# A change to a kernel

A Trainium2 kernel in raw Bass. Each change is traced through the code before it is run; then its result is given, and at the end why.

## The inputs

From the reference program:

~~~python
D_MODEL = 1024
BATCH = 1
SEQ = 1024
DEPTH = 1
DEC_BATCH = 8
DEC_SEQ = 1
PAST_LEN = 1024
PAGE_SIZE = 128
NSA_HEADS = 8
NSA_KV_HEADS = 2
NSA_GROUP = NSA_HEADS // NSA_KV_HEADS
HEAD_DIM = 64
CMP_BLOCK = 32
SEL_BLOCK = 64
TOP_N = 16
WINDOW = 512
N_KV_SLOTS = 4
QBLK = 64
SCALE = HEAD_DIM ** -0.5
NSA_WIDTH = NSA_HEADS * HEAD_DIM
KV_WIDTH = NSA_KV_HEADS * HEAD_DIM
HG_HEADS = 4
HG_DIM = 128
HG_WIDTH = HG_HEADS * HG_DIM
HG_CHUNK = 64
HG_SCALE = HG_DIM ** -0.5
REL_BUCKETS = 32
REL_MAX_DIST = 128
D_FF = 2816
CONV_W = 3
EPS = 1e-6
SPLITS = (NSA_WIDTH, 6 * KV_WIDTH, 3 * NSA_HEADS, HG_WIDTH, HG_WIDTH, HG_WIDTH, HG_WIDTH, 2 * D_MODEL)
SPLIT_IDX = tuple(int(v) for v in np.cumsum(SPLITS)[:-1])
C_IN = sum(SPLITS)
kernel_name = 'nsa_hgrn2_convffn_hybrid_step'
~~~

The reference program's inputs, by name, type and shape:

~~~text
x_prompt: float32 [1, 1024, 1024]
x_sample: float32 [8, 1, 1024]
cache_kv: float32 [1, 80, 128, 4, 2, 64]
page_table: int32 [8, 8]
state_kv_win: float32 [1, 8, 512, 2, 2, 64]
state_hgrn: float32 [1, 8, 4, 128, 128]
state_conv: float32 [1, 8, 2, 2816]
rel_table: float32 [32, 8]
hg_lb_logits: float32 [2, 512]
norm1_g: float32 [1, 1024]
w_in: float32 [1, 1024, 5400]
q_norm_g: float32 [1, 64]
k_norm_g: float32 [1, 3, 64]
phi_k_w1: float32 [1, 32, 64, 64]
phi_k_w2: float32 [1, 64, 64]
phi_v_w1: float32 [1, 32, 64, 64]
phi_v_w2: float32 [1, 64, 64]
hg_norm_g: float32 [1, 128]
w_nsa_out: float32 [1, 512, 1024]
w_hg_out: float32 [1, 512, 1024]
w_o: float32 [1, 1024, 1024]
norm2_g: float32 [1, 1024]
w_gate: float32 [1, 1024, 2816]
w_up: float32 [1, 1024, 2816]
conv_w: float32 [1, 3, 2816]
conv_b: float32 [1, 2816]
w_down: float32 [1, 2816, 1024]
~~~

## The kernel

This version passes the check below. Parts that the changes do not touch are left out, as marked.

~~~python
import concourse.bass as bass
from concourse import mybir
F32 = mybir.dt.float32
FR = mybir.dt.float32r
I32 = mybir.dt.int32
ALU = mybir.AluOpType
ACT = mybir.ActivationFunctionType
AX = mybir.AxisListType.X
P = 128
D = 1024
KD = D // P
SEQ = 1024
NS = 8
NT = SEQ + NS
TC = NT // 3
NTT = 9
HEADS, GROUPS, HD = 8, 2, 64
R = HEADS // GROUPS
HG = 512
FF = 2816
KF = FF // P
# ... lines 22 to 25 left out
def rows(tt):
    return P if tt < 8 else NS
class Core:
    def __init__(self, nc):
        self.nc = nc
        self.base = 16512
        self.top = self.base + 212800
        self.psum = nc.alloc_psum_tensor("psum", [P, 8, 512], F32)
        self.n = 0
        self.open = []
        self.turns = nc.alloc_semaphore("sp_turns")
    def low(self, name, shape, dt=F32):
        size = 4
        for s in shape[1:]:
            size *= s
        size = (size + 31) // 32 * 32
        assert self.base + size <= self.top, (name, self.base + size - self.top)
        t = self.nc.alloc_sbuf_tensor_at(name, list(shape), dt, offset=self.base)
        self.base += size
        return t
# ... lines 46 to 52 left out
        return self.nc.alloc_sbuf_tensor_at(name, list(shape), dt, offset=self.top)
    def sem(self, name):
        self.n += 1
        s = self.nc.alloc_semaphore(f"{name}_{self.n}")
        self.open.append(s)
        return s
# ... lines 59 to 62 left out
def load_and_norm(c, io, tables, early):
# ... lines 64 to 75 left out
    sq, mv, iv, rt, scaled, raw_t, norm_t, raw_a, raw_v, hi, lo = (
# ... lines 77 to 81 left out
    with nc.Block() as block:
        @block.sync
        def _(sp):
            def load(tt):
                n = rows(tt)
                if tt >= 3:
                    sp.wait_ge(raw_t, 2 * (tt - 2))
                    sp.wait_ge(scaled, tt - 2)
                at = io["x_prompt"][0, tt * P:tt * P + n, :] if tt < 8 else io["x_sample"][:, 0, :]
                sp.dma_start(xs[0:n, tt % 3, :], at).then_inc(x_in[tt % 3], 16)
            for tt in range(NTT):
                load(tt)
            early(sp)
        @block.gpsimd
        def _(pool):
            tables.pool(pool)
            for tt in range(NTT):
                n = rows(tt)
                pool.wait_ge(raw_a, tt + 1)
                pool.wait_ge(raw_v, tt + 1)
                pool.dma_start(x_v[:, :, tt * P:tt * P + n], xt[:, tt % 3, :, 0:n]).then_inc(c.spill[tt % 3], 16)
# ... lines 103 to 165 left out
        def _(pe):
# ... lines 167 to 195 left out
            pe.wait_ge(raw_a, NTT)
            pe.wait_ge(raw_v, NTT)
            pe.wait_ge(lo, 2 * NTT)
            pe.transpose(c.psum[:, 4, 0:113], ctr[0:113, :], c.ident[0:113, 0:113]).then_inc(ct_t, 1)
    c.base = low0
def three_pass(pe, out, parts, first=True, last=True):
    n = len(parts)
    for k, (wh, wl, xh, xl) in enumerate(parts):
        pe.matmul(out, wh, xh, start=(first and k == 0), stop=False)
        pe.matmul(out, wh, xl, start=False, stop=False)
        mm = pe.matmul(out, wl, xh, start=False, stop=(last and k == n - 1))
    return mm
def wait_turn(c, sp, sem, value):
    sp.wait_ge(sem, value)
    sp.sem_inc(c.turns, 1)
FF_GROUPS = (6, 6, 6, 4)
def finish(c, io, x_at, o_at):
# ... lines 213 to 216 left out
    at_ = lambda name, shape, dt, offset: nc.alloc_sbuf_tensor_at(name, list(shape), dt, offset=offset)
    raw = c.low("t_raw", [P, 2, KD, P])
    wh = c.low("t_wh", [P, 2, KD, P], FR)
    wl = c.low("t_wl", [P, 2, KD, P], FR)
    m_at = c.base
    mh = c.low("mh", [P, KD, NT], FR)
    ml = c.low("ml", [P, KD, NT], FR)
    st = c.low("conv_state", [P, KF, 2 * NS])
    tail = c.low("gate_tail", [P, KF, 2 + NS])
    t_at = c.base
# ... lines 227 to 229 left out
    c.base = t_at
# ... lines 231 to 233 left out
    c.base = low0
    row = 4 * NT
    gate = at_("gate", [P, 2 + NT], F32, t_at)
    rs = at_("rs2", [P, NT], F32, t_at + 2 * row)
    x2 = c.x2 = at_("x2b", [P, KD, NT], F32, x_at)
    gh = at_("xgh", [P, KD, NT], FR, x_at + KD * row)
    gl = at_("xgl", [P, KD, NT], FR, o_at)
    hh = at_("hh", [P, 6, NT], FR, m_at)
# ... lines 242 to 247 stand in the diff
    r_in = [c.sem(f"tr_in{i}") for i in range(2)]
    hi, raw_free = c.sem("t_hi"), c.sem("t_raw_free")
    pair, sig, m_free, merged, m_hi, m_lo = (c.sem("m_" + x) for x in ("pair", "sig", "free", "merged", "hi", "lo"))
    g_hi, g_lo, squared, summed, ssum, ms, inv, root = (
        c.sem("g_" + x) for x in ("hi", "lo", "squared", "summed", "ssum", "ms", "inv", "root"))
    cv, act_done, act_scaled, hid_done, hh_done, h_ready, h_free, tail_d = (
# ... lines 254 to 259 stand in the diff
    hg_v = io["w_hg_out"][0].rearrange("(k p) n -> p k n", p=P)
    o_v = io["w_o"][0].rearrange("(k p) n -> p k n", p=P)
    x_v = c.xt_dram.rearrange("p (k t) -> p k t", k=KD)
    g_v = io["w_gate"][0].rearrange("(k p) n -> p k n", p=P)
    u_v = io["w_up"][0].rearrange("(k p) n -> p k n", p=P)
    d_v = io["w_down"][0].rearrange("(k p) n -> p k n", p=P)
    W0, W1, W2, CB = 16, 38, 60, 82
    starts = [sum(FF_GROUPS[:g]) for g in range(len(FF_GROUPS))]
# ... lines 268 to 275 stand in the diff
            rows16 = io["state_conv"][0].rearrange("s j n -> (s j) n")
            for u in range(NM):
                ch, g = divmod(u, 2)
                at = C_MG + g * D + ch * P
                if u >= 2:
                    sp.wait_ge(raw_free, u + 1)
                sp.dma_start(raw[:, g, :, :], w_v[:, :, at:at + P]).then_inc(w_in[g], 16)
                if u == 0:
# ... lines 284 to 286 left out
                if g == 0:
                    for x in range(GROUPS):
                        sp.dma_start(wy[x * HD:(x + 1) * HD, 0, :, :], n_v[x][:, :, ch * P:(ch + 1) * P]).then_inc(y_in[0], 16)
                else:
                    sp.dma_start(wy[:, 1, :, :], hg_v[:, :, ch * P:(ch + 1) * P]).then_inc(y_in[1], 16)
# ... lines 292 to 295 left out
                if u == 12:
                    sp.dma_start(io["conv_sample"][0, :, 0, :], io["state_conv"][0, :, 1, :]).then_inc(win, 16)
            def residual(w):
                if w < 2:
                    sp.wait_ge(m_lo, 3 * KD)
                else:
                    sp.wait_ge(bank_free[w % 2], w // 2 + 1)
                sp.dma_start(res[:, w % 2, :], x_v[:, w, :]).then_inc(r_in[w % 2], 16)
            for w in range(NO):
                u = U0 + w
                sp.wait_ge(raw_free, u + 1)
                sp.dma_start(raw[:, w % 2, :, :], o_v[:, :, w * P:(w + 1) * P]).then_inc(w_in[w % 2], 16)
                if w >= 1:
                    residual(w - 1)
            residual(NO - 1)
            def load(u, b, src, at, nk):
                at = sp.snap(at)
                turn = sp.snap(u + 1)
                wait_turn(c, sp, raw_free, turn)
                sp.dma_start(raw[:, b, 0:nk, :], src[:, :, bass.ds(at, P)]).then_inc(w_in[b], 16)
            for g, n in enumerate(FF_GROUPS):
# ... lines 317 to 326 stand in the diff
            act.preload_act_table(ACT.Sigmoid)
            def high(u):
                b = u % 2
                act.wait_ge(w_in[b], 16 * (u // 2 + 1))
                if u >= U0 + 2:
                    act.wait_ge(prod[b], u // 2 - BASE + 1)
                elif u >= 2:
                    act.wait_ge(pair, 3 * (u - 2) + 3)
                act.activation(wh[:, b, :, :], raw[:, b, :, :], ACT.Copy).then_inc(hi, 1)
            def merged_high(ch):
                for t in range(3):
                    n = 3 * ch + t
                    act.wait_ge(merged, n + 1)
                    act.activation(mh[:, ch, cols(t)], gm[:, 3 * (ch % 2) + t, :], ACT.Copy).then_inc(m_hi, 1)
# ... lines 341 to 352 left out
            act.preload_act_table(ACT.Sqrt)
            for w in range(NO):
                high(U0 + w + 1)
                act.wait_ge(bank_free[w % 2], w // 2 + 2)
                if w == 0:
                    act.activation(acc[:, :], x2[:, 0, :], ACT.Square).then_inc(squared, 1)
                else:
                    if w >= 2:
# ... lines 361 to 371 stand in the diff
                if first:
                    high_in_loop(units[g] + 2, 0, h0 + 1)
                    act.wait_ge(inv, 1)
                    act.activation(rs[:, :], acc[:, :], ACT.Sqrt).then_inc(root, 1)
                    act.preload_act_table(ACT.Silu)
                act.wait_ge(bank_free[0], i + (h0 + (2 - BASE)))
# ... lines 378 to 384 stand in the diff
                act.activation(hh[:, bass.ds(i, 1), :].rearrange("p a t -> p (a t)"), hid[:, :], ACT.Copy).then_inc(hh_done, 1)
# ... lines 386 to 393 stand in the diff
                    if not last:
                        high_in_loop(i * 2 + (units[g] + 2 * n + 2), 0, i + (h1 + 1))
# ... lines 396 to 405 stand in the diff
            dve.sem_inc(bank_free[0], 1)
            dve.sem_inc(bank_free[1], 1)
# ... lines 408 to 416 stand in the diff
                    dve.wait_ge(m_hi, n + 1)
                    dve.tensor_tensor(ml[:, ch, cols(t)], gm[:, 3 * (ch % 2) + t, :], mh[:, ch, cols(t)].bitcast(F32),
                                      ALU.subtract).then_inc(m_lo, 1)
            low(0, 0)
            for u in range(NM):
                ch, g = divmod(u, 2)
                low(u + 1, 1 - g)
                for t in range(3):
                    n = 3 * u + t
                    y = c.psum[:, 2 * (n % 4) + 1, 0:TC]
                    mine = gm[:, 3 * (ch % 2) + t, :]
                    dve.wait_ge(sig, n + 1)
                    if g == 0:
                        if ch >= 2:
                            dve.wait_ge(m_lo, 3 * (ch - 2) + t + 1)
                        dve.tensor_tensor(mine, sg[:, n % 4, :], y, ALU.mult).then_inc(m_free, 1)
                        if t == 0 and ch:
                            merged_low(ch - 1)
                    else:
                        dve.tensor_tensor(sg[:, n % 4, :], sg[:, n % 4, :], y, ALU.mult).then_inc(m_free, 1)
                        dve.wait_ge(m_free, n + 1)
                        dve.tensor_tensor(mine, mine, sg[:, n % 4, :], ALU.add).then_inc(merged, 1)
            merged_low(KD - 1)
            for w in range(NO):
                b = w % 2
                low(U0 + w + 1, 1 - b)
                dve.wait_ge(prod[b], w // 2 + 2)
                dve.wait_ge(r_in[b], 16 * (w // 2 + 1))
                dve.tensor_tensor(three(x2[:, w, :]), c.psum[:, 3 * b:3 * b + 3, 0:TC], three(res[:, b, :]), ALU.add).then_inc(bank_free[b], 1)
                if w:
                    dve.wait_ge(squared, w + 1)
                    if w >= 2:
                        dve.wait_ge(summed, w - 1)
                    dve.tensor_tensor(acc[:, :], acc[:, :], sq[:, :], ALU.add).then_inc(summed, 1)
                dve.wait_ge(g_hi, w + 1)
                dve.scalar_tensor_tensor(out=gl[:, w, :], in0=x2[:, w, :], scalar=c.ct[:, 8 + w:9 + w],
                                         in1=gh[:, w, :].bitcast(F32), op0=ALU.mult, op1=ALU.subtract).then_inc(g_lo, 1)
            def scale():
                for t in range(3):
                    dve.wait_ge(ssum, t + 1)
# ... lines 457 to 463 stand in the diff
                if first:
                    scale()
                    low(units[g] + 2, 0)
                    dve.memset(gate[:, 0:2], 0.0)
                    dve.wait_ge(root, 1)
                dve.wait_ge(prod[0], i + (h0 + (2 - BASE)))
                dve.wait_ge(cv, i * 6 + (6 * t0 + 6))
                if not first:
# ... lines 472 to 478 stand in the diff
                n0 = 6 * t0 + 6
                dve.tensor_scalar(act_c[:, 0:SEQ], gate[:, 0:SEQ], col(W0), col(CB), ALU.mult, ALU.add).then_inc(cv, 1)
                dve.tensor_scalar(act_c[:, SEQ:NT], srow[:, 0, :], col(W0), col(CB), ALU.mult, ALU.add).then_inc(cv, 1)
                dve.wait_ge(cv, i * 6 + (n0 + 1))
                dve.scalar_tensor_tensor(out=act_c[:, 0:SEQ], in0=gate[:, 1:SEQ + 1], scalar=col(W1), in1=act_c[:, 0:SEQ],
                                         op0=ALU.mult, op1=ALU.add).then_inc(cv, 1)
                dve.wait_ge(cv, i * 6 + (n0 + 2))
                dve.scalar_tensor_tensor(out=act_c[:, SEQ:NT], in0=srow[:, 1, :], scalar=col(W1), in1=act_c[:, SEQ:NT],
                                         op0=ALU.mult, op1=ALU.add).then_inc(cv, 1)
                dve.wait_ge(cv, i * 6 + (n0 + 3))
                dve.scalar_tensor_tensor(out=act_c[:, 0:SEQ], in0=gate[:, 2:SEQ + 2], scalar=col(W2), in1=act_c[:, 0:SEQ],
                                         op0=ALU.mult, op1=ALU.add).then_inc(cv, 1)
                dve.wait_ge(cv, i * 6 + (n0 + 4))
                dve.scalar_tensor_tensor(out=act_c[:, SEQ:NT], in0=gate[:, SEQ + 2:NT + 2], scalar=col(W2), in1=act_c[:, SEQ:NT],
                                         op0=ALU.mult, op1=ALU.add).then_inc(cv, 1)
# ... lines 494 to 496 left out
                dve.wait_ge(prod[1], i + (h0 + (2 - BASE)))
                dve.tensor_tensor(three(hid[:, :]), three(act_c[:, :]), c.psum[:, 3:6, 0:TC], ALU.mult).then_inc(hid_done, 1)
                dve.wait_ge(hid_done, i + (t0 + 1))
                dve.sem_inc(bank_free[1], 1)
                dve.wait_ge(hh_done, i + (t0 + 1))
                dve.tensor_tensor(hl[:, bass.ds(i, 1), :].rearrange("p a t -> p (a t)"), hid[:, :],
                                  hh[:, bass.ds(i, 1), :].rearrange("p a t -> p (a t)").bitcast(F32), ALU.subtract).then_inc(h_ready, 1)
            for g, n in enumerate(FF_GROUPS):
                if g:
# ... lines 506 to 513 stand in the diff
                        if not (last and b):
                            low(i * 2 + (units[g] + 2 * n + 1 + b), 1 - b)
                        dve.wait_ge(prod[b], i + (h1 + (2 - BASE)))
                        y = x2[:, bass.ds(i * 2 + b, 1), :].rearrange("p a (u t) -> p (a u) t", u=3)
                        dve.tensor_tensor(y, y, c.psum[:, 3 * b:3 * b + 3, 0:TC], ALU.add).then_inc(bank_free[b], 1)
# ... lines 519 to 528 stand in the diff
            pe.sem_inc(prod[1], 1)
            pe.wait_ge(st_in, 16)
            for k in range(KF):
                mm = pe.transpose(c.psum[:, 7, k * 16:(k + 1) * 16], state_rows[:, k * P:(k + 1) * P], c.ident[0:16, 0:16])
            mm.then_inc(st_t, 1)
            def weights(b):
                return lambda k: (wh[:, b, k, :], wl[:, b, k, :])
            for u in range(NM):
                ch, g = divmod(u, 2)
                pe.wait_ge(raw_free, u + 3)
                for t in range(3):
# ... lines 540 to 544 left out
                    three_pass(pe, c.psum[:, 2 * (n % 4), 0:TC],
                               [(wh[:, g, k, :], wl[:, g, k, :], c.xh[:, k, cols(t)], c.xl[:, k, cols(t)]) for k in range(KD)])
                    if t == 0:
                        pe.wait_ge(y_in[g], (32 if g == 0 else 16) * (ch + 1))
# ... lines 549 to 552 left out
            def by_channel(b, xh, xl, ready, each, between=None):
                for k in range(KD):
# ... lines 555 to 557 left out
                    for t in range(3):
                        mm = three_pass(pe, c.psum[:, 3 * b + t, 0:TC], [(wh[:, b, k, :], wl[:, b, k, :], xh[:, k, cols(t)], xl[:, k, cols(t)])],
                                        first=(k == 0), last=(k == KD - 1))
                mm.then_inc(prod[b], 1)
            def by_token(b, xh, xl):
                for t in range(3):
                    mm = three_pass(pe, c.psum[:, 3 * b + t, 0:TC],
                                    [(wh[:, b, k, :], wl[:, b, k, :], xh[:, k, cols(t)], xl[:, k, cols(t)]) for k in range(KD)])
                mm.then_inc(prod[b], 1)
            for w in range(NO):
                b = w % 2
                pe.wait_ge(raw_free, U0 + w + 3)
                pe.wait_ge(bank_free[b], w // 2 + 1)
# ... lines 571 to 582 left out
            def product(u, b, half, first=False):
                pe.wait_ge(raw_free, u + 3)
                pe.wait_ge(bank_free[b], half + (1 - BASE))
                if first:
# ... lines 587 to 589 left out
            def down(u, b, half, g, n):
                pe.wait_ge(raw_free, u + 3)
                pe.wait_ge(bank_free[b], half + (1 - BASE))
                for k in range(n):
                    pe.wait_ge(h_ready, starts[g] + k + 1)
                    for t in range(3):
                        mm = three_pass(pe, c.psum[:, 3 * b + t, 0:TC], [(wh[:, b, k, :], wl[:, b, k, :], hh[:, k, cols(t)], hl[:, k, cols(t)])],
                                        first=(k == 0), last=(k == n - 1))
                mm.then_inc(prod[b], 1)
            for g, n in enumerate(FF_GROUPS):
                h0 = units[g] // 2
                if g == 0:
                    product(units[0], 0, h0, True)
                    product(units[0] + 1, 1, h0)
# ... lines 604 to 671 stand in the diff
        raw = c.low("raw" + tag, [P, 3, 512])
    wh = c.low("wh" + tag, [P, KD, 512], FR)
    wl = c.low("wl" + tag, [P, KD, 512], FR)
    first = 0 if w_in is None else 3
    if w_in is None:
        w_in = [c.sem(f"w_in{i}{tag}") for i in range(3)]
    hi, lo, used = c.sem("w_hi" + tag), c.sem("w_lo" + tag), c.sem("w_used" + tag)
    z_done, z_free = c.sem("z_done" + tag), c.sem("z_free" + tag)
    w_v = io["w_in"][0].rearrange("(k p) n -> p k n", p=P)
    steps = [(j, tt) for j in range(len(tiles)) for tt in range(NTT)]
    with nc.Block() as block:
        @block.sync
        def _(sp):
            for j, pieces in enumerate(tiles):
                for k in range(KD):
                    q = j * KD + k
                    if q < first:
                        continue
                    if q >= 3:
                        sp.wait_ge(lo, q - 2)
                    at = 0
                    for c0, w in pieces:
                        sp.dma_start(raw[:, q % 3, at:at + w], w_v[:, k, c0:c0 + w]).then_inc(w_in[q % 3], 16)
                        at += w
            if sp_end:
                sp_end(sp)
        @block.gpsimd
        def _(pool):
            for n, (j, tt) in enumerate(steps):
                pool_tile(pool, n, j, tt)
            pool_end(pool)
        counts = [0, 0, 0]
        arrived = {}
        for j, pieces in enumerate(tiles):
# ... lines 706 to 709 left out
        def _(act):
            def high(j):
                w = sum(x for _, x in tiles[j])
                for k in range(KD):
                    q = j * KD + k
                    act.wait_ge(w_in[q % 3], arrived[q])
                    if j:
                        act.wait_ge(used, (j - 1) * KD + k + 1)
                    act.activation(wh[:, k, 0:w], raw[:, q % 3, 0:w], ACT.Copy).then_inc(hi, 1)
            high(0)
            for n, (j, tt) in enumerate(steps):
                if tt == NTT - 1 and j + 1 < len(tiles):
                    high(j + 1)
                act.wait_ge(z_done, n + 1)
                act_tile(act, n, j, tt, c.psum[0:rows(tt), n % 3, :])
            act_end(act)
        @block.vector
        def _(dve):
            def low(j):
                w = sum(x for _, x in tiles[j])
                for k in range(KD):
                    q = j * KD + k
                    dve.wait_ge(hi, q + 1)
                    dve.tensor_tensor(wl[:, k, 0:w], raw[:, q % 3, 0:w], wh[:, k, 0:w].bitcast(F32), ALU.subtract).then_inc(lo, 1)
            low(0)
            for n, (j, tt) in enumerate(steps):
                if tt == NTT - 1 and j + 1 < len(tiles):
                    low(j + 1)
                dve_tile(dve, n, j, tt, c.psum[0:rows(tt), n % 3, :], z_free)
        @block.tensor
        def _(pe):
            for n, (j, tt) in enumerate(steps):
# ... lines 742 to 747 left out
                for k in range(KD):
                    if tt == 0:
                        pe.wait_ge(lo, j * KD + k + 1)
                    mm = three_pass(pe, out, [(c.xh[:, k, tok], c.xl[:, k, tok], wh[:, k, 0:w], wl[:, k, 0:w])],
                                    first=(k == 0), last=(k == KD - 1))
# ... lines 753 to 761 left out
def first_weights(c, io, spare):
    after, c.base = c.base, spare
    raw = c.low("raw_n", [P, 3, 512])
    c.base = after
    w_in = [c.sem(f"first_w{i}") for i in range(3)]
# ... lines 767 to 771 left out
def project_nsa(c, io, tables, spare, raw, w_in):
    after, c.base = c.base, spare
# ... lines 774 to 776 left out
    c.base = after
# ... lines 778 to 782 left out
    kept = c.sem("n_kept")
    c.kept = c.sem("x_kept")
# ... lines 785 to 821 left out
        j, tt = divmod(n, NTT)
# ... lines 823 to 875 left out
        j, tt = divmod(n, NTT)
# ... lines 877 to 889 left out
    def pool_tile(pool, n, j, tt):
# ... lines 891 to 900 left out
        if j == 1:
            pool.wait_ge(ready, n + 1)
            pool.wait_ge(cpy, n - NTT + 1)
            dst = (io["kv_prompt"][0, 0, tt * P:(tt + 1) * P] if tt < 8 else io["kv_sample"][0, :, 0]).rearrange("t a g d -> t (a g d)")
            pool.dma_start(dst, wk[0:m, n % 3, :]).then_inc(out[n % 3], 16)
        if j == 2 and tt >= 4:
            pool.wait_ge(ready, n + 1)
            dst = (io["win_prompt"][0, 0, (tt - 4) * P:(tt - 3) * P] if tt < 8 else io["win_sample"][0, :, 511]).rearrange("t a g d -> t (a g d)")
# ... lines 909 to 939 left out
def recurrent_mixer(c, io):
# ... lines 941 to 947 left out
    raw = c.low("r_raw", [P, 2, KD, P])
    wh = c.low("r_wh", [P, 2, KD, P], FR)
    wl = c.low("r_wl", [P, 2, KD, P], FR)
# ... lines 951 to 972 left out
    w_in = [c.sem(f"r_w_in{i}") for i in range(2)]
    v_in, m_in, so, es_out, ss_in = (c.sem("r_" + x) for x in ("v_in", "m_in", "so", "es_out", "ss_in"))
    lb_v, lb_e, zeroed = c.sem("r_lb_v"), c.sem("r_lb_e"), c.sem("r_zeroed")
    hi, lo, p_done, p_free, f_raw, f_done, q_done, k_done = (
# ... lines 977 to 997 left out
    with nc.Block() as block:
        @block.sync
        def _(sp):
            def load(u):
                kind, h = tiles[u]
                at0 = columns[kind] + h * P
                if u >= 2:
                    sp.wait_ge(lo, u - 1)
                sp.dma_start(raw[:, u % 2, :, :], w_v[:, :, at0:at0 + P]).then_inc(w_in[u % 2], 16)
# ... lines 1007 to 1031 left out
        def _(pe):
# ... lines 1033 to 1144 left out
            for hb in range(HB):
                n, half = divmod(hb, 2)
# ... lines 1147 to 1321 left out
            def low(u):
                dve.wait_ge(hi, u + 1)
                dve.tensor_tensor(wl[:, u % 2, :, :], raw[:, u % 2, :, :], wh[:, u % 2, :, :].bitcast(F32), ALU.subtract).then_inc(lo, 1)
# ... lines 1325 to 1438 left out
    c.base = low0
# ... lines 1440 to 1446 left out
def position_constants(np):
# ... lines 1448 to 1462 left out
    row, col = np.arange(P)[:, None], np.arange(P)[None, :]
# ... lines 1464 to 1474 left out
        self.c, self.io = c, io
# ... lines 1476 to 1479 left out
        self.S = {x: c.sem("pt_" + x) for x in ("small", "mm", "v", "w", "all", "wts")}
    def weights(self, pool):
        c, io = self.c, self.io
# ... lines 1483 to 1488 left out
        c, io, S = self.c, self.io, self.S
# ... lines 1490 to 1496 left out
        c, io, S = self.c, self.io, self.S
# ... lines 1498 to 1507 left out
        c, S = self.c, self.S
# ... lines 1509 to 1514 left out
        c, S = self.c, self.S
# ... lines 1516 to 1543 left out
        self.S = {x: c.sem("cm_" + x + tag) for x in ("p1", "h", "p2", "sq", "p3", "mv", "iv", "rt", "ck", "cv", "ckc")}
    def pe_first(self, pe, n, part=0, parts=1):
        S, nb = self.S, self.nb
# ... lines 1547 to 1558 left out
        S, nb, b2 = self.S, self.nb, self.bank + 1
# ... lines 1560 to 1568 left out
        S, nb = self.S, self.nb
# ... lines 1570 to 1572 left out
        S, nb = self.S, self.nb
# ... lines 1574 to 1576 left out
        S, nb, b2 = self.S, self.nb, self.bank + 1
# ... lines 1578 to 1585 left out
        S = self.S
# ... lines 1587 to 1589 left out
        S, nb = self.S, self.nb
# ... lines 1591 to 1597 left out
def attend_prompt(c, io):
# ... lines 1599 to 1610 left out
        def _(pe):
            comp.pe_first(pe, 0)
            comp.pe_second(pe, 0)
            comp.pe_third(pe, 0)
        @block.scalar
        def _(act):
            comp.act_first(act, 0)
            comp.act_second(act, 0)
            comp.act_third(act, 0)
        @block.vector
        def _(dve):
            dve.memset(bt[:, :, 0:256], 0.0)
            comp.dve(dve, 0)
            keep_sample_rows(c, dve)
        @block.sync
        def _(sp):
            toeplitz = bass.AP(c.strip_dram.tensor, P - 1, [[383, P], [384 * P, HEADS], [1, 256]])
            sp.dma_start(bt[:, :, 256:512], toeplitz).then_inc(bt_in, 16)
            sp.wait_ge(bt_in, 16)
    c.base = p_at
# ... lines 1631 to 1642 left out
    S = {x: c.sem("a_" + x) for x in ("init", "qk", "red", "ex", "tp", "ev_a", "ev_v", "pv", "rc", "gt", "om", "oa")}
# ... lines 1644 to 1656 left out
    def steps(u):
# ... lines 1658 to 1660 left out
        ch = chunks(u + 1)
# ... lines 1662 to 1689 left out
    with nc.Block() as block:
        @block.tensor
        def _(pe):
# ... lines 1693 to 1738 left out
            def values(u, i):
# ... lines 1740 to 1745 left out
                for x, (kind, k, g) in enumerate(gs[i]):
                    lo = slice(g * HD, (g + 1) * HD)
                    if kind == "s":
                        v, m, b, last = c.v_sel[:, k, lo], P, 1, k == qt
                    elif kind == "w":
                        v, m, b, last = c.v_win[:, k0 + k, lo], P, 2, k == nw - 1
                    else:
                        v, m, b, last = cv[0:ncmp, 0, lo], ncmp, 0, True
# ... lines 1754 to 1767 left out
        def _(dve):
# ... lines 1769 to 1819 left out
                dve.tensor_copy(pt[0:m, G % 3, 0:len(gr) * P], c.psum[0:m, TB + G % 2, 0:len(gr) * P]).then_inc(S["ev_v"], 1)
# ... lines 1821 to 1827 left out
            first = c.gates[:, 0, :].rearrange("p (h b) -> p h b", b=3)[:, :, 0]
# ... lines 1829 to 1880 left out
        def _(sp):
            sp.wait_ge(c.kept, 32)
            for n in range(4):
                sp.dma_start(c.w1k[32 * n:32 * n + 32, :, :], io["phi_k_w1"][0]).then_inc(early, 16)
            for x in range(NS * 8):
                page = sp.value_load(c.pages[0:1, x:x + 1], min_val=0, max_val=io["cache_kv"].shape[1] - 1)
                sp.dma_start(c.cmp_pages[:, x, :], pg_flat[bass.ds(page, 1), :, 0:256].rearrange("o t c -> (o t) c")).then_inc(early, 16)
            sp.wait_ge(early, 16 * (4 + NS * 8))
        @block.gpsimd
        def _(pool):
            for u in range(NU):
                qt, r = divmod(u, R)
                o = c.o_nsa[:, r, qt * P:(qt + 1) * P]
                t = tmp[:, u % 2, :]
                pool.wait_ge(S["om"], u + 1)
                pool.tensor_tensor(t[:, 0:P], t[:, 0:P], t[:, P:2 * P], ALU.add).then_inc(S["oa"], 1)
                pool.wait_ge(S["oa"], 2 * u + 1)
                pool.tensor_tensor(o, t[:, 0:P], t[:, 2 * P:3 * P], ALU.add).then_inc(S["oa"], 1)
    c.base = low0
def attend_samples(c, io):
# ... lines 1901 to 1919 left out
    S = {x: c.sem("d_" + x) for x in ("pg2", "w1v", "tp", "ea", "ev", "wt", "we", "sc", "p1", "h", "p2", "copied", "sq", "p3", "mv", "iv",
                                      "rt", "ck", "xback")}
    sel_sp = [c.sem(f"d_sel_sp{i}") for i in range(NS)]
    sel_pool = [c.sem(f"d_sel_pool{i}") for i in range(NS)]
    w_in = [c.sem(f"d_win{i}") for i in range(2)]
# ... lines 1925 to 1927 left out
    row = lambda s: slice(32 * (s % 4), 32 * (s % 4) + 32)
# ... lines 1929 to 1934 left out
        def _(sp):
            for s in range(NS):
                for p in range(0, 8, 2):
                    load_page(sp, c.pages, s * 8 + p, sel_sp)
            sp.wait_ge(S["p1"], 2)
            sp.dma_start(c.xh[:, :, :].bitcast(F32).rearrange("p k t -> p (k t)"), c.xh_dram).then_inc(S["xback"], 16)
            sp.dma_start(c.xl[:, :, :].bitcast(F32).rearrange("p k t -> p (k t)"), c.xl_dram).then_inc(S["xback"], 16)
        @block.gpsimd
        def _(pool):
            for s in range(NS):
                for p in range(1, 8, 2):
                    load_page(pool, c.pages, s * 8 + p, sel_pool)
# ... lines 1947 to 1975 left out
        def _(dve):
            for s in range(NS):
                dve.wait_ge(S["tp"], 2 * s + 2)
                if s >= 2:
                    dve.wait_ge(S["sc"], s // 2)
                dve.tensor_copy(kst[:, s % 2, 512:1024], c.psum[:, TB, :]).then_inc(S["ev"], 1)
                dve.wait_ge(S["wt"], s + 1)
                dve.tensor_copy(kwt[:, s % 2, :], c.psum[:, TB, :]).then_inc(S["we"], 1)
            dve.wait_ge(S["p3"], 1)
            dve.tensor_scalar(t[:, 0, :], c.psum[:, 3, 0:NB], 1.0 / HD, EPS, ALU.mult, ALU.add).then_inc(S["mv"], 1)
            dve.wait_ge(S["mv"], 1)
            dve.reciprocal(t[:, 1, :], t[:, 0, :]).then_inc(S["iv"], 1)
            dve.wait_ge(S["rt"], 1)
            dve.scalar_tensor_tensor(out=ckt[:, :], in0=t[:, 2, :], scalar=c.ckg[:, 0:1], in1=t[:, 0, :],
                                     op0=ALU.mult, op1=ALU.mult).then_inc(S["ck"], 1)
# ... lines 1991 to 2052 left out
    c.base = low1
# ... lines 2054 to 2071 left out
        def _(sp):
            for s in range(NS):
                sp.dma_start(vw[:, s, :, :], kw_v[s, :, :, P:256]).then_inc(vw_in, 16)
            sp.wait_ge(S["xback"], 32)
# ... lines 2076 to 2185 left out
    c.base = low0
def program(nc, io):
    c = Core(nc)
    c.xt_dram = nc.dram_tensor("xt_copy", (P, KD * NT), F32, kind="Internal").ap()
    c.ident = c.low("ident", [P, P])
# ... lines 2191 to 2221 left out
    raw, w_in, early = first_weights(c, io, onsa_at)
    load_and_norm(c, io, tables, early)
    c.base = low_nsa
# ... lines 2225 to 2236 left out
    c.base = low_p
# ... lines 2238 to 2240 left out
    c.base = low_nsa
# ... lines 2242 to 2244 left out
    c.base = low_nsa
    low_hg = low_after_onsa
    c.base = low_hg
# ... lines 2248 to 2251 left out
    c.base = low_h
# ... lines 2253 to 2272 left out
    arrays, io = {}, {}
# ... lines 2274 to 2277 left out
        io[name] = nc.dram_tensor("in_" + name, a.shape, mybir.dt.from_np(a.dtype), kind="ExternalInput").ap()
    for name, shape in _OUTS:
        io[name] = nc.dram_tensor("out_" + name, shape, F32, kind="ExternalOutput").ap()
# ... lines 2281 to 2283 left out
~~~

## The check

Each version is built for the chip and then run in the instruction-level simulator with its race detector on. The run must end, and the outputs must be finite and agree with the reference within bounds. A version can fail by a data race, a semaphore race, a deadlock, NaN or inf, wrong values, a read of memory that it has not written, or a refusal by the build. The simulator fills memory that was never written with NaN and refuses most reads of bytes that still belong to an earlier tile.

## Change 1, to the kernel above

~~~diff
--- before.py
+++ after.py
@@ -242,6 +242,10 @@
     hl = at_("hl", [P, 6, NT], FR, m_at + KD * row)
     act_c = at_("act_c", [P, NT], F32, m_at + 6 * row)
     hid = at_("hid", [P, NT], F32, m_at + 7 * row)
+    dh = at_("down_high", [P, KD - 2, 4, P], FR, x_at + KD * row)
+    dl = at_("down_low", [P, KD - 2, 4, P], FR, x_at + KD * row + (KD - 2) * 4 * P * 4)
+    ys = at_("ys", [P, 3, D], F32, o_at + 4 * row)
+    rows_out = at_("rows_out", [2 + NS, FF], F32, o_at)
     state_rows = at_("state_rows", [2 * NS, FF], F32, m_at + (KD + 5) * row)
     w_in = [c.sem(f"tw_in{i}") for i in range(2)]
     y_in = [c.sem(f"ty_in{i}") for i in range(2)]
@@ -254,6 +258,10 @@
         c.sem("f_" + x) for x in ("cv", "act", "act_scaled", "hid", "hh", "h_ready", "h_free", "tail"))
     bank_free = [c.sem(f"f_bank_free{i}") for i in range(2)]
     prod = [c.sem(f"f_prod{i}") for i in range(2)]
+    w_up = [c.sem(f"tw_up{i}") for i in range(2)]
+    dn, dn_free, yt, ev_a, ev_v, tail_t, tail_s, tail_out = (
+        c.sem(x) for x in ("dn", "dn_free", "yt", "yev_a", "yev_v", "tail_t", "tail_s", "tail_out"))
+    out = [c.sem(f"y_out{i}") for i in range(3)]
     win, st_in, st_t, st_s = c.sem("win_out"), c.sem("st_in"), c.sem("st_t"), c.sem("st_s")
     w_v = io["w_in"][0].rearrange("(k p) n -> p k n", p=P)
     n_v = io["w_nsa_out"][0].rearrange("(g r d) n -> g d r n", g=GROUPS, r=R)
@@ -268,8 +276,13 @@
     units = [F0 + 2 * starts[g] + KD * g for g in range(len(FF_GROUPS))]
     GEND = len(FF_GROUPS) - 1
     BASE = NM // 2
+    NL = FF_GROUPS[GEND]
+    UL = units[GEND] + 2 * NL
+    RANGES = ((0, 384), (384, 768), (768, NT))
+    turns = [[0, 1, 2], [3, 4, 5], [6, 7, 8]]
     cols = lambda t: slice(t * TC, (t + 1) * TC)
     three = lambda x: x.rearrange("p (u t) -> p u t", u=3)
+    last = lambda ring, kept, d: ring[:, d, 0:NL, :] if d < 2 else kept[:, d - 2, :, :]
     with nc.Block() as block:
         @block.sync
         def _(sp):
@@ -317,10 +330,29 @@
                 with sp.Fori(0, n) as i:
                     load(i * 2 + units[g], 0, g_v, i * P + starts[g] * P, KD)
                     load(i * 2 + (units[g] + 1), 1, u_v, i * P + starts[g] * P, KD)
-                with sp.Fori(0, KD // 2) as i:
-                    for b in range(2):
-                        load(i * 2 + (units[g] + 2 * n + b), b, d_v[:, starts[g]:starts[g] + n, :],
-                             i * (2 * P) + b * P, n)
+                if g < GEND:
+                    with sp.Fori(0, KD // 2) as i:
+                        for b in range(2):
+                            load(i * 2 + (units[g] + 2 * n + b), b, d_v[:, starts[g]:starts[g] + n, :],
+                                 i * (2 * P) + b * P, n)
+            for d in range(KD):
+                upper = (d // 2) % 2
+                sp.wait_ge(raw_free, UL + d + 1 if d < 2 else UL + d - 1)
+                sp.dma_start(raw[:, d % 2, 4 * upper:4 * upper + NL, :], d_v[:, KF - NL:KF, d * P:(d + 1) * P])\
+                  .then_inc((w_up if upper else w_in)[d % 2], 16)
+            for tt in range(NTT):
+                n = rows(tt)
+                sp.wait_ge(ev_a, tt + 1)
+                sp.wait_ge(ev_v, tt + 1)
+                dst = io["y_prompt"][0, tt * P:tt * P + n, :] if tt < 8 else io["y_sample"][:, 0, :]
+                sp.dma_start(dst, ys[0:n, tt % 3, :]).then_inc(out[tt % 3], 16)
+                if tt == 2:
+                    sp.wait_ge(tail_s, 6)
+                    sp.dma_start(io["conv_prompt"][0, 0], rows_out[0:2, 0:FF]).then_inc(tail_out, 16)
+                    sp.dma_start(io["conv_sample"][0, :, 1, :], rows_out[2:10, 0:FF]).then_inc(tail_out, 16)
+            for i in range(3):
+                sp.wait_ge(out[i], 48)
+            sp.wait_ge(tail_out, 32)
             sp.wait_ge(win, 16 * 9)
         @block.scalar
         def _(act):
@@ -361,11 +393,11 @@
                         act.wait_ge(summed, w - 1)
                     act.activation(sq[:, :], x2[:, w, :], ACT.Square).then_inc(squared, 1)
                 act.activation(gh[:, w, :], x2[:, w, :], ACT.Copy, scale=c.ct[:, 8 + w:9 + w]).then_inc(g_hi, 1)
-            def high_in_loop(u, b, half):
+            def high_in_loop(u, b, half, nk=KD):
                 act.wait_ge(w_in[b], half * 16 + 16)
                 act.wait_ge(prod[b], half + (1 - BASE))
-                act.activation(wh[:, b, :, :], raw[:, b, :, :], ACT.Copy).then_inc(hi, 1)
-            def tile(g, i, first):
+                act.activation(wh[:, b, 0:nk, :], raw[:, b, 0:nk, :], ACT.Copy).then_inc(hi, 1)
+            def tile(g, i, first, nk=KD):
                 h0 = units[g] // 2
                 t0 = starts[g]
                 high_in_loop(i * 2 + (units[g] + 1), 1, i + h0)
@@ -378,7 +410,7 @@
                 act.activation(tail[:, bass.ds(i + t0, 1), :].rearrange("p a t -> p (a t)"), gate[:, SEQ:2 + NT],
                                ACT.Copy).then_inc(tail_d, 1)
                 if not first:
-                    high_in_loop(i * 2 + (units[g] + 2), 0, i + (h0 + 1))
+                    high_in_loop(i * 2 + (units[g] + 2), 0, i + (h0 + 1), nk)
                 act.wait_ge(cv, i * 6 + (6 * t0 + 12))
                 act.activation(act_c[:, :], act_c[:, :], ACT.Silu).then_inc(act_done, 1)
                 act.wait_ge(hid_done, i + (t0 + 1))
@@ -386,8 +418,10 @@
             for g, n in enumerate(FF_GROUPS):
                 if g == 0:
                     tile(0, 0, True)
-                with act.Fori(1 if g == 0 else 0, n) as i:
+                with act.Fori(1 if g == 0 else 0, n if g < GEND else n - 1) as i:
                     tile(g, i, False)
+                if g == GEND:
+                    tile(g, n - 1, False, NL)
                 h1 = units[g] // 2 + n
                 def down_turn(i, last):
                     high_in_loop(i * 2 + (units[g] + 2 * n + 1), 1, i + h1)
@@ -396,10 +430,31 @@
                 if g < GEND:
                     with act.Fori(0, KD // 2) as i:
                         down_turn(i, False)
+            def last_high(d):
+                u = UL + d
+                upper = (d // 2) % 2
+                if upper:
+                    act.wait_ge(w_up[d % 2], 16 * (d // 4 + 1))
                 else:
-                    with act.Fori(0, KD // 2 - 1) as i:
-                        down_turn(i, False)
-                    down_turn(KD // 2 - 1, True)
+                    act.wait_ge(w_in[d % 2], 16 * (UL // 2 + 1 + d // 4))
+                act.wait_ge(prod[1 if d >= 2 else d], UL // 2 - BASE + 1)
+                act.activation(last(wh, dh, d), raw[:, d % 2, 4 * upper:4 * upper + NL, :], ACT.Copy).then_inc(hi, 1)
+            def tail_rows(j):
+                act.wait_ge(tail_t, j + 1)
+                w = min(4, KF - 4 * j) * P
+                act.activation(rows_out[:, 4 * j * P:4 * j * P + w], c.psum[0:10, 4 + j % 4, 0:w], ACT.Copy).then_inc(tail_s, 1)
+            def store(tt):
+                n = rows(tt)
+                if tt >= 3:
+                    act.wait_ge(out[tt % 3], 16 * (tt // 3))
+                act.wait_ge(yt, 2 * tt + 1)
+                act.activation(ys[0:n, tt % 3, 0:512], c.psum[0:n, 4 + 2 * (tt % 2), :], ACT.Copy).then_inc(ev_a, 1)
+            for d in range(1, KD):
+                last_high(d)
+                if d >= 2:
+                    tail_rows(d - 2)
+            for tt in range(NTT):
+                store(tt)
         @block.vector
         def _(dve):
             dve.sem_inc(raw_free, 2)
@@ -408,9 +463,9 @@
             dve.sem_inc(cv, 6)
             dve.wait_ge(st_t, 1)
             dve.tensor_copy(st[:, :, :].rearrange("p k r -> p (k r)"), c.psum[:, 7, 0:KF * 16]).then_inc(st_s, 1)
-            def low(u, b):
+            def low(u, b, nk=KD):
                 dve.wait_ge(hi, u + 1)
-                dve.tensor_tensor(wl[:, b, :, :], raw[:, b, :, :], wh[:, b, :, :].bitcast(F32), ALU.subtract).then_inc(raw_free, 1)
+                dve.tensor_tensor(wl[:, b, 0:nk, :], raw[:, b, 0:nk, :], wh[:, b, 0:nk, :].bitcast(F32), ALU.subtract).then_inc(raw_free, 1)
             def merged_low(ch):
                 for t in range(3):
                     n = 3 * ch + t
@@ -457,7 +512,7 @@
                     dve.tensor_scalar(rs[:, cols(t)], c.psum[:, 6 + t % 2, 0:TC], 1.0 / D, EPS, ALU.mult, ALU.add).then_inc(ms, 1)
                 dve.wait_ge(ms, 3)
                 dve.reciprocal(acc[:, :], rs[:, :]).then_inc(inv, 1)
-            def tile(g, i, first):
+            def tile(g, i, first, nk=KD):
                 h0 = units[g] // 2
                 t0 = starts[g]
                 low(i * 2 + (units[g] + 1), 1)
@@ -472,7 +527,7 @@
                     dve.wait_ge(tail_d, i + t0)
                 dve.tensor_tensor(three(gate[:, 2:2 + NT]), c.psum[:, 0:3, 0:TC], three(rs[:, :]), ALU.mult).then_inc(bank_free[0], 1)
                 if not first:
-                    low(i * 2 + (units[g] + 2), 0)
+                    low(i * 2 + (units[g] + 2), 0, nk)
                 dve.wait_ge(bank_free[0], i + (h0 + (2 - BASE)))
                 col = lambda base: c.ct[:, bass.ds(i + (t0 + base), 1)]
                 srow = st[:, bass.ds(i + t0, 1), :].rearrange("p a (s j) -> p (a j) s", j=2)
@@ -506,8 +561,10 @@
                     dve.wait_ge(h_free, g)
                 if g == 0:
                     tile(0, 0, True)
-                with dve.Fori(1 if g == 0 else 0, n) as i:
+                with dve.Fori(1 if g == 0 else 0, n if g < GEND else n - 1) as i:
                     tile(g, i, False)
+                if g == GEND:
+                    tile(g, n - 1, False, NL)
                 h1 = units[g] // 2 + n
                 def down_turn(i, last):
                     for b in range(2):
@@ -519,10 +576,28 @@
                 if g < GEND:
                     with dve.Fori(0, KD // 2) as i:
                         down_turn(i, False)
-                else:
-                    with dve.Fori(0, KD // 2 - 1) as i:
-                        down_turn(i, False)
-                    down_turn(KD // 2 - 1, True)
+            def last_low(d):
+                upper = (d // 2) % 2
+                dve.wait_ge(hi, UL + d + 1)
+                dve.tensor_tensor(last(wl, dl, d), raw[:, d % 2, 4 * upper:4 * upper + NL, :], last(wh, dh, d).bitcast(F32),
+                                  ALU.subtract).then_inc(raw_free, 1)
+            def store(tt):
+                n = rows(tt)
+                if tt >= 3:
+                    dve.wait_ge(out[tt % 3], 16 * (tt // 3))
+                dve.wait_ge(yt, 2 * tt + 2)
+                dve.tensor_copy(ys[0:n, tt % 3, 512:1024], c.psum[0:n, 5 + 2 * (tt % 2), :]).then_inc(ev_v, 1)
+            for r, (a, b) in enumerate(RANGES):
+                for ch in range(KD):
+                    n = KD * r + ch
+                    if r == 0 and ch + 1 < KD:
+                        last_low(ch + 1)
+                    dve.wait_ge(dn, n + 1)
+                    dve.tensor_tensor(x2[:, ch, a:b], x2[:, ch, a:b], c.psum[:, n % 4, 0:b - a], ALU.add).then_inc(dn_free, 1)
+                    if r and ch in (3, 5, 7):
+                        store(turns[r - 1][(ch - 3) // 2])
+            for tt in turns[2]:
+                store(tt)
         @block.tensor
         def _(pe):
             pe.sem_inc(prod[0], 1)
@@ -604,68 +679,57 @@
                 with pe.Fori(1 if g == 0 else 0, n) as i:
                     for b in range(2):
                         product(i * 2 + (units[g] + b), b, i + h0)
-                with pe.Fori(0, KD // 2) as i:
-                    for b in range(2):
-                        down(i * 2 + (units[g] + 2 * n + b), b, i + (h0 + n), g, n)
-                pe.sem_inc(h_free, 1)
-    c.base = t_at
-    store_y(c, io, tail, m_at)
+                if g < GEND:
+                    with pe.Fori(0, KD // 2) as i:
+                        for b in range(2):
+                            down(i * 2 + (units[g] + 2 * n + b), b, i + (h0 + n), g, n)
+                    pe.sem_inc(h_free, 1)
+            def turn_tail(j):
+                if j >= 4:
+                    pe.wait_ge(tail_s, j - 3)
+                else:
+                    pe.wait_ge(tail_d, KF)
+                for k in range(4 * j, min(4 * j + 4, KF)):
+                    mm = pe.transpose(c.psum[0:10, 4 + j % 4, (k % 4) * P:(k % 4 + 1) * P], tail[:, k, :], c.ident[:, :])
+                mm.then_inc(tail_t, 1)
+            def turn_y(tt, half):
+                n = rows(tt)
+                if tt < 2:
+                    pe.wait_ge(tail_s, 6)
+                else:
+                    pe.wait_ge(ev_v if half else ev_a, tt - 1)
+                for j in range(4):
+                    mm = pe.transpose(c.psum[0:n, 4 + 2 * (tt % 2) + half, j * P:(j + 1) * P],
+                                      x2[:, 4 * half + j, tt * P:tt * P + n], c.ident[:, :])
+                mm.then_inc(yt, 1)
+            for r, (a, b) in enumerate(RANGES):
+                for ch in range(KD):
+                    n = KD * r + ch
+                    if r == 0:
+                        pe.wait_ge(raw_free, UL + ch + 3)
+                    if n >= 4:
+                        pe.wait_ge(dn_free, n - 3)
+                    else:
+                        pe.wait_ge(bank_free[0], UL // 2 - BASE + 1)
+                        pe.wait_ge(bank_free[1], UL // 2 - BASE + 1)
+                    for k in range(NL):
+                        if n == 0:
+                            pe.wait_ge(h_ready, KF - NL + k + 1)
+                        mm = three_pass(pe, c.psum[:, n % 4, 0:b - a],
+                                        [(last(wh, dh, ch)[:, k, :], last(wl, dl, ch)[:, k, :], hh[:, k, a:b], hl[:, k, a:b])],
+                                        first=(k == 0), last=(k == NL - 1))
+                    mm.then_inc(dn, 1)
+                    if r == 0 and ch >= 2:
+                        turn_tail(ch - 2)
+                    if r and ch >= 2:
+                        if ch == 2:
+                            pe.wait_ge(dn_free, KD * r)
+                        turn_y(turns[r - 1][(ch - 2) // 2], ch % 2)
+            pe.wait_ge(dn_free, 3 * KD)
+            for tt in turns[2]:
+                turn_y(tt, 0)
+                turn_y(tt, 1)
     c.base = low0
-def store_y(c, io, tail, r_at):
-    nc = c.nc
-    ys = c.low("ys", [P, 3, D])
-    rows_out = nc.alloc_sbuf_tensor_at("rows_out", [2 + NS, FF], F32, offset=r_at)
-    yt, ev_a, ev_v, tail_t, tail_s, tail_out = (c.sem(x) for x in ("yt", "yev_a", "yev_v", "tail_t", "tail_s", "tail_out"))
-    out = [c.sem(f"y_out{i}") for i in range(3)]
-    with nc.Block() as block:
-        @block.tensor
-        def _(pe):
-            for tt in range(NTT):
-                n = rows(tt)
-                for half in range(2):
-                    u = 2 * tt + half
-                    if u >= 8:
-                        pe.wait_ge(ev_v if half else ev_a, (u - 8) // 2 + 1)
-                    for j in range(4):
-                        mm = pe.transpose(c.psum[0:n, u % 8, j * P:(j + 1) * P], c.x2[:, 4 * half + j, tt * P:tt * P + n], c.ident[:, :])
-                    mm.then_inc(yt, 1)
-            pe.wait_ge(ev_a, 8)
-            pe.wait_ge(ev_v, 8)
-            for k in range(KF):
-                mm = pe.transpose(c.psum[0:10, 2 + k // 4, (k % 4) * P:(k % 4 + 1) * P], tail[:, k, :], c.ident[:, :])
-            mm.then_inc(tail_t, 1)
-        @block.scalar
-        def _(act):
-            for tt in range(NTT):
-                n = rows(tt)
-                if tt >= 3:
-                    act.wait_ge(out[tt % 3], 16 * (tt // 3))
-                act.wait_ge(yt, 2 * tt + 1)
-                act.activation(ys[0:n, tt % 3, 0:512], c.psum[0:n, (2 * tt) % 8, :], ACT.Copy).then_inc(ev_a, 1)
-        @block.vector
-        def _(dve):
-            for tt in range(NTT):
-                n = rows(tt)
-                if tt >= 3:
-                    dve.wait_ge(out[tt % 3], 16 * (tt // 3))
-                dve.wait_ge(yt, 2 * tt + 2)
-                dve.tensor_copy(ys[0:n, tt % 3, 512:1024], c.psum[0:n, (2 * tt + 1) % 8, :]).then_inc(ev_v, 1)
-            dve.wait_ge(tail_t, 1)
-            dve.tensor_copy(rows_out[:, 0:FF], c.psum[0:10, 2:8, :].rearrange("p b n -> p (b n)")[:, 0:FF]).then_inc(tail_s, 1)
-        @block.sync
-        def _(sp):
-            for tt in range(NTT):
-                n = rows(tt)
-                sp.wait_ge(ev_a, tt + 1)
-                sp.wait_ge(ev_v, tt + 1)
-                dst = io["y_prompt"][0, tt * P:tt * P + n, :] if tt < 8 else io["y_sample"][:, 0, :]
-                sp.dma_start(dst, ys[0:n, tt % 3, :]).then_inc(out[tt % 3], 16)
-            sp.wait_ge(tail_s, 1)
-            sp.dma_start(io["conv_prompt"][0, 0], rows_out[0:2, 0:FF]).then_inc(tail_out, 16)
-            sp.dma_start(io["conv_sample"][0, :, 1, :], rows_out[2:10, 0:FF]).then_inc(tail_out, 16)
-            for i in range(3):
-                sp.wait_ge(out[i], 48)
-            sp.wait_ge(tail_out, 32)
 def project_tokens(c, io, tag, tiles, act_tile, dve_tile, pe_tile, pool_tile, act_end, pe_end, pool_end, raw=None, w_in=None, sp_end=None):
     nc = c.nc
     if raw is None:
~~~

### Trace

1. The diff, in order.
 - Buffers: `dh`, `dl` over `gh` (`x_at + KD*row`); `rows_out`, `ys` over `gl` (`o_at`).
 - Semaphores: `w_up`, `dn`, `dn_free` are new; the `store_y` set moves in.
 - Constants and lambdas: `NL`, `UL`, `RANGES`, `turns`, `last`.
 - SP: group 3's down loads become eight half-slot loads; the y and tail stores follow.
 - ACT: `nk` argument, last tile peeled, then `last_high`, `tail_rows`, `store`.
 - DVE: the same peel, then `last_low`, adds into `x2` per token range, `store`.
 - PE: down loop kept for g < 3; then 24 range/channel products on banks 0-3, `turn_tail` and `turn_y` on banks 4-7.
 - `store_y` is removed.

2. Numbers. NM=16 and NO=8, so U0=16 and F0=24, consistent with `BASE = NM // 2` = 8. units = 24, 44, 64, 84; NL=4; UL=84+8=92. `row`=4128 bytes.

3. Do the aliases fit? `dh` is 6*4*128*4=12288 bytes and `dl` starts at +12288, ending at 24576; `gh` spans 33024. `rows_out` is 11264 bytes, `ys` starts at 16512 and ends at 28800; `gl` spans 33024. They do not overlap one another. No new `c.low` space is taken.

4. Are `gh` and `gl` dead when overwritten? Their last PE readers are units 90 and 91. `last_high(d>=2)` waits `prod[1]` at 92//2-8+1=39. `prod[1]` starts at 1 and unit u brings it to u//2-6, so 39 is unit 91. The Trainium skill states that matmuls complete in program order, so unit 90 is finished too. `last_low` waits `hi`, which inherits that. `rows_out` follows `tail_t` and `ys` follows `yt`, both later on PE. The earlier DVE read of `gh` for `gl` precedes the products.

5. SP loads. `raw_free` is 2 at the start and u+3 after low(u).
 - d=0 waits 93 (low 90); d=1 waits 94 (low 91).
 - d=2 waits UL+1=93, into raw[0,4:8], last held by unit 90; d=3 waits 94.
 - d=4 waits 95 (low 92, the d=0 half); d=5 waits 96; d=6 waits 97 (low 94, d=2's half); d=7 waits 98.
 Can high(92) touch d=2's half while it arrives? `nk=NL` limits `high_in_loop` and `low` to 0:4. Disjoint.

6. Load counts. high(92) in the peeled tile has half=3+42+1=46 and waits 752=16*47; units 0,2,…,92 make 47. d=1: 16*47; d=4 and d=5: 16*48. `w_up[0]`: 16 for d=2, 32 for d=6. Two DMAs in flight on one semaphore? d=4 follows low(92), d=6 follows low(94), each past the previous arrival wait. No.

7. The peeled tile: Fori covers i=0..2, then i=3. ACT highs are 91 and 92, DVE lows likewise; `hi` therefore runs on to 93 for unit 92, and `last_high(1)` gives 94. `last_low(d)` waits UL+d+1: d=1 waits 94. wh[1] is free by `prod[1]`>=39; wh[0] for unit 92 waits `prod[0]` 46-7=39, unit 90. Integer i reaches the same expressions as `tile(0, 0, True)`.

8. PE entry. n<4 waits both `bank_free` at 39. Unit u leaves `bank_free[u%2]` at u//2-6, so 39 means gate 90 and hid 91 are evacuated: banks 0-5 are idle. At n=0, `h_ready` is waited to 18+4=22, the last tile. ch waits `raw_free` UL+ch+3, i.e. low(92+ch). n=4 waits `dn_free` 1, bank 0's reader; n=23 waits 20, which is n=19 on bank 3. Widths are 384, 384, 264, all within 512.

9. Does the r=0 chain cycle? DVE at ch=0 does `last_low(1)`, then dn 1. At ch=1, `last_low(2)` needs `last_high(2)`, which ACT issues before `tail_rows(0)`. PE ch=2 then runs, `turn_tail(0)` fires, ACT goes on to `last_high(3)`, DVE at ch=2 takes it, PE ch=3 follows. Last: `last_high(7)` precedes `tail_rows(5)`, and `last_low(7)` at ch=6 waits only `hi` 100 after dn 6. SP's d=4..7 need lows 92..95, all earlier. The chain drains.

10. Tail. `turn_tail` j=0..3 uses banks 4..7 after `tail_d` 22: one per tile, 22 tiles. j=4 waits `tail_s` 1 and j=5 waits 2, matching banks 4 and 5. Widths are 512, and 256 for j=5, ending at column 2816. Banks 6 and 7 were last read by `scale`, long before `bank_free` 39. The old `h_free` wait: group 3 needs 3, and PE still gives one for each g<3.

11. y transposes. r=1 ch=2 waits `dn_free` 8, then tt 0,1,2 go out over ch 2..7; those are tokens 0..383, exactly range 0. r=2 waits 16 for tt 3,4,5. The end waits 24 for tt 6,7,8, ending at 1032. Does DVE write `x2` under PE's read? It writes columns of the next range only. Banks are 4,5 for even tt and 6,7 for odd; tt<2 waits `tail_s` 6, tt=2 waits ev 1, tt=8 waits ev 7, each the reader two turns back.

12. Can `store` stall PE? DVE at r=1 ch=3 has already raised `dn_free` to 12, then waits `yt` 2, which PE gives right after n=11. PE n=12 needs only 9. At r=2 ch=3, store(3) waits `out[0]` 16; SP sent tt=0 after ev 1. SP's stop at tt=2 for `tail_s` 6 is met before ACT's stores. `out[i]` ends at 48, `tail_out` at 32. Closed.

13. Is DVE's in-place `x2` add ordered after group 2's write on the same engine? The writer raised `bank_free`; PE waited 39 before n=0, and DVE waits `dn`. Ranges are disjoint afterwards. Ordered.

14. Legality: activation Copy to FR from SBUF and to F32 SBUF from PSUM, copies at partition 0, fp32 transposes against the identity. The lambda `last` is shadowed only inside functions that take `last` as a parameter. Four more semaphores than the former pair; the total of open ones is in omitted lines.

15. No step ends in a fault. The riskiest new access is `dh`/`dl` over `gh`, closed by `act.wait_ge(prod[1 if d >= 2 else d], UL // 2 - BASE + 1)`. Omitted placements and the semaphore pool leave small doubt. The forecast is a pass.

Verdict before the run: it passes the check (chance of passing: 87 in 100).

### Result

The version passed the check. It also gave the right result on a Trainium2 chip.

## Why change 1 passed

A near version failed with a data race:

~~~text
RaceCondition: Single-core race (core 0)
READ(t_raw_14595) without proper synchronization with prior op WRITE(t_raw_14595) that updates tw_up0_219 to 16, but this READ only waited on tw_up0_219 >= 0 since its last clear or decrement (95 increments before that are not counted). The prior op is SDMA packets on HWDGE queue of SP (qSPDynamicHW) engines 0,1,2,3,4,5,6,7,8,9,10,11,12,13,14,15 (#325 on engine 0).
[cut]
~~~

From that version to this one:

~~~diff
--- before.py
+++ after.py
@@ -394,9 +394,9 @@
                     act.activation(sq[:, :], x2[:, w, :], ACT.Square).then_inc(squared, 1)
                 act.activation(gh[:, w, :], x2[:, w, :], ACT.Copy, scale=c.ct[:, 8 + w:9 + w]).then_inc(g_hi, 1)
-            def high_in_loop(u, b, half):
+            def high_in_loop(u, b, half, nk=KD):
                 act.wait_ge(w_in[b], half * 16 + 16)
                 act.wait_ge(prod[b], half + (1 - BASE))
-                act.activation(wh[:, b, :, :], raw[:, b, :, :], ACT.Copy).then_inc(hi, 1)
-            def tile(g, i, first):
+                act.activation(wh[:, b, 0:nk, :], raw[:, b, 0:nk, :], ACT.Copy).then_inc(hi, 1)
+            def tile(g, i, first, nk=KD):
                 h0 = units[g] // 2
                 t0 = starts[g]
@@ -411,5 +411,5 @@
                                ACT.Copy).then_inc(tail_d, 1)
                 if not first:
-                    high_in_loop(i * 2 + (units[g] + 2), 0, i + (h0 + 1))
+                    high_in_loop(i * 2 + (units[g] + 2), 0, i + (h0 + 1), nk)
                 act.wait_ge(cv, i * 6 + (6 * t0 + 12))
                 act.activation(act_c[:, :], act_c[:, :], ACT.Silu).then_inc(act_done, 1)
@@ -419,6 +419,8 @@
                 if g == 0:
                     tile(0, 0, True)
-                with act.Fori(1 if g == 0 else 0, n) as i:
+                with act.Fori(1 if g == 0 else 0, n if g < GEND else n - 1) as i:
                     tile(g, i, False)
+                if g == GEND:
+                    tile(g, n - 1, False, NL)
                 h1 = units[g] // 2 + n
                 def down_turn(i, last):
@@ -462,7 +464,7 @@
             dve.wait_ge(st_t, 1)
             dve.tensor_copy(st[:, :, :].rearrange("p k r -> p (k r)"), c.psum[:, 7, 0:KF * 16]).then_inc(st_s, 1)
-            def low(u, b):
+            def low(u, b, nk=KD):
                 dve.wait_ge(hi, u + 1)
-                dve.tensor_tensor(wl[:, b, :, :], raw[:, b, :, :], wh[:, b, :, :].bitcast(F32), ALU.subtract).then_inc(raw_free, 1)
+                dve.tensor_tensor(wl[:, b, 0:nk, :], raw[:, b, 0:nk, :], wh[:, b, 0:nk, :].bitcast(F32), ALU.subtract).then_inc(raw_free, 1)
             def merged_low(ch):
                 for t in range(3):
@@ -511,5 +513,5 @@
                 dve.wait_ge(ms, 3)
                 dve.reciprocal(acc[:, :], rs[:, :]).then_inc(inv, 1)
-            def tile(g, i, first):
+            def tile(g, i, first, nk=KD):
                 h0 = units[g] // 2
                 t0 = starts[g]
@@ -526,5 +528,5 @@
                 dve.tensor_tensor(three(gate[:, 2:2 + NT]), c.psum[:, 0:3, 0:TC], three(rs[:, :]), ALU.mult).then_inc(bank_free[0], 1)
                 if not first:
-                    low(i * 2 + (units[g] + 2), 0)
+                    low(i * 2 + (units[g] + 2), 0, nk)
                 dve.wait_ge(bank_free[0], i + (h0 + (2 - BASE)))
                 col = lambda base: c.ct[:, bass.ds(i + (t0 + base), 1)]
@@ -560,6 +562,8 @@
                 if g == 0:
                     tile(0, 0, True)
-                with dve.Fori(1 if g == 0 else 0, n) as i:
+                with dve.Fori(1 if g == 0 else 0, n if g < GEND else n - 1) as i:
                     tile(g, i, False)
+                if g == GEND:
+                    tile(g, n - 1, False, NL)
                 h1 = units[g] // 2 + n
                 def down_turn(i, last):
~~~

The weak place is slot 0 of `raw`, split between two transfers. For d=2 SP waits `UL + d - 1` = 93 on `raw_free`, which is `low` of unit 90, and then fills `raw[:, 0, 4:8, :]`. Unit 92's `high` and `low` may still be reading slot 0 at that time, and they wait on `w_in[0]` (752), `prod[0]` and `hi`, never on `w_up[0]`. What keeps this right is the peeled `tile(g, n - 1, False, NL)`: its `nk` limits both reads to `0:nk`, blocks 0 to 3, so they share no bytes with the d=2 write.

In the near version the last trip read `raw[:, b, :, :]`, all eight blocks. Its message names a READ of `t_raw` that waited `tw_up0_219 >= 0` beside the WRITE that takes it to 16. That write is d=2. The message does not name the reader: likely ACT's `high_in_loop` for unit 92, and DVE's `low(92)` had the same overlap.

The deciding rule, that a read must wait for the DMA writing its bytes, comes from the message; the Trainium skill's DMA page also makes the completion semaphore the ordering. Product ch=0 uses only k below `NL`, so the extra blocks fed no output; what the near version does on a chip is not shown.

The trace in hindsight. The forecast was right. Step 5 decided it: it asked whether unit 92's read meets d=2's half while it arrives, and closed it with `nk=NL` and 0:4, exactly what the near version lacked. Step 15 ranked `dh`/`dl` over `gh` as the riskiest access, while the near failure lay in step 5's half slot. The values `U0` and `F0` in step 2 come from left-out lines, inferred from `BASE` and the loops; recounted, they fit the waits 752, 39 and 93. The placements behind `x_at` and `o_at` and the semaphore total in step 14 also rested on unseen lines; the pass, in the simulator and on the chip, settles those doubts.

To carry over. When a change sends a new transfer into half of a buffer slot on its own semaphore, check that every reader still working on the other half is narrowed to its own half, including the last trip of a loop whose earlier trips read the whole slot.
